# A change to a kernel

A Trainium2 kernel in raw Bass. Each change is traced through the code before it is run; then its result is given, and at the end why.

## The inputs

From the reference program:

~~~python
D_MODEL = 1024
BATCH = 1
SEQ = 2048
DEPTH = 2
DEC_BATCH = 8
DEC_SEQ = 16
PAST_LEN = 128
CHUNK = 64
N_PAST_CHUNKS = 8
PAST_BAND = N_PAST_CHUNKS * CHUNK
BAND = (N_PAST_CHUNKS + 1) * CHUNK
MIX_WIDTH = 3 * D_MODEL // 4
X_WIDTH = D_MODEL // 4
D_INNER = MIX_WIDTH + X_WIDTH
HD_A = 64
H_A = MIX_WIDTH // HD_A
REL_CLIP = 128
DK_B = 128
DV_B = 128
H_B = MIX_WIDTH // DK_B
H_X = 4
HD_X = X_WIDTH // H_X
N_MEM = 256
N_MIXERS = 2
N_A = (DEPTH + 1) // 2
N_B = DEPTH // 2
D_PROJ = 3 * MIX_WIDTH + X_WIDTH + D_INNER
EPS = 1e-6
NEG = -1e30
F32 = jnp.float32
kernel_name = 'hybrid_streaming_encoder_step'
_drawn_inputs = setup_inputs
def setup_inputs(seed: int = 0) -> dict:
    key = jax.random.key(seed)
    ks = jax.random.split(key, 18)
    band_len = min(PAST_BAND, PAST_LEN)
    def nrm(k, shape, s=1.0):
        return s * jax.random.normal(k, shape, F32)
    return {
        'x_prompt': nrm(ks[0], (BATCH, SEQ, D_MODEL)),
        'x_sample': nrm(ks[1], (DEC_BATCH, DEC_SEQ, D_MODEL)),
        'cache_a_k': nrm(ks[2], (N_A, DEC_BATCH, band_len, H_A, HD_A)),
        'cache_a_v': nrm(ks[3], (N_A, DEC_BATCH, band_len, H_A, HD_A)),
        'state_b': nrm(ks[4], (N_B, DEC_BATCH, H_B, DK_B, DV_B), 0.3),
        'cache_mem_k': nrm(ks[5], (DEPTH, DEC_BATCH, N_MEM, H_X, HD_X)),
        'cache_mem_v': nrm(ks[6], (DEPTH, DEC_BATCH, N_MEM, H_X, HD_X)),
        'mem_prompt': nrm(ks[7], (BATCH, N_MEM, D_MODEL)),
        'ln_g': 1.0 + nrm(ks[8], (DEPTH, D_MODEL), 0.02),
        'w_in': nrm(ks[9], (DEPTH, D_MODEL, D_PROJ), D_MODEL ** -0.5),
        'w_out': nrm(ks[10], (DEPTH, D_INNER, D_MODEL), D_INNER ** -0.5),
        'rel_bias_table': nrm(ks[11], (N_A, H_A, 2 * REL_CLIP + 1), 0.5),
        'lower_bounds': nrm(ks[12], (N_B, MIX_WIDTH)),
        'hgrn_norm_g': 1.0 + nrm(ks[13], (N_B, MIX_WIDTH), 0.02),
        'mem_norm_g': 1.0 + nrm(ks[14], (DEPTH, D_MODEL), 0.02),
        'w_mem_kv': nrm(ks[15], (DEPTH, D_MODEL, 2 * X_WIDTH), D_MODEL ** -0.5),
        'final_g': 1.0 + nrm(ks[16], (D_MODEL,), 0.02),
    }
def setup_inputs(seed=0):
    import zlib
    import numpy as np
    out = dict(_drawn_inputs(seed))
    spreads = {}
    factors = {'hgrn_norm_g': 6.024, 'mem_norm_g': 2.773, 'final_g': 2.858}
    for name, (base, spread) in spreads.items():
        noise = np.random.default_rng([zlib.crc32(name.encode()), seed]).standard_normal(out[name].shape)
        drawn = base * np.exp(spread * noise) if base else spread * noise
        out[name] = __import__('jax').numpy.asarray(drawn.astype(out[name].dtype))
    for name, factor in factors.items():
        out[name] = (out[name] * factor).astype(out[name].dtype)
    return out
~~~

## The kernel

This version passes the check below. Parts that the changes do not touch are left out, as marked.

~~~python
from contextlib import ExitStack
import concourse.bass as bass
from concourse import mybir
F32 = mybir.dt.float32
F32R = mybir.dt.float32r
U32 = mybir.dt.uint32
ALU = mybir.AluOpType
ACT = mybir.ActivationFunctionType
AX_X = mybir.AxisListType.X
P = 128
D = 1024
KD = D // P
# ... lines 13 to 32 left out
PASSES, TERMS, WPAIRS = NT // 4, 7, NG // 2
STEPS = TERMS * WPAIRS
ORDER = [0, 1, 2] + list(range(GG // 2, NG // 2)) + list(range(3, GG // 2))
def place(step):
    p, r = divmod(step, STEPS)
# ... lines 38 to 44 left out
def wait(eng, sem, value):
    if not (isinstance(value, int) and value <= 0):
        eng.wait_ge(sem, value)
def counted(eng, value):
    return value if isinstance(value, int) else eng.to_reg(value)
def sweep(eng, first, last, per, body):
# ... lines 51 to 53 left out
    if n > 1:
        with eng.Fori(1, n) as i:
# ... lines 56 to 82 left out
class Ahead:
# ... lines 84 to 88 left out
    def wait(self, eng):
        eng.wait_ge(self.sem, 16 * len(self.loads))
class Keep:
# ... lines 92 to 102 left out
    def widen(self, eng, ext, ext_row, h):
        eng.wait_ge(self.s_row, 16)
        eng.dma_start(ext[h:h + 1], ext_row[h:h + 1].unsqueeze(1).to_broadcast([1, P, 768])).then_inc(self.s_ext, 16)
class Early:
# ... lines 107 to 132 left out
    def left(self, eng, s_stx):
        eng.wait_ge(self.s_ko, 16 * 5)
        eng.wait_ge(self.s_last, 16)
        for i in range(2):
            eng.wait_ge(s_stx[i], 16 * (NT // 2))
# ... lines 138 to 189 left out
class Sample:
    STEPS = 4
    def __init__(self, sem, sb, far):
        self.ins = sb("sm_in", [P, 4, MIX])
# ... lines 194 to 239 left out
class Halves:
    SLOTS = TERMS + 2
    SUMS = {0: ((0, 0), (1, 1), ALU.add), 2: ((1, 0), (0, 0), ALU.subtract), 4: ((0, 1), (1, 1), ALU.subtract),
            5: ((0, 0), (0, 1), ALU.add), 6: ((1, 0), (1, 1), ALU.add)}
    PLAIN = {1: (0, 0), 3: (1, 1)}
    def __init__(self, nc, sem, l):
        self.nc, self.l = nc, l
        self.sum, self.hi, self.lo = {}, {}, {}
        self.s_raw, self.s_hi, self.s_lo, self.s_add = (sem(f"x{l}_{n}") for n in ("raw", "hi", "lo", "add"))
# ... lines 249 to 266 left out
    def source(self, p, j):
        if p == 0:
            return self.raw0[self.PLAIN[j]][:] if j in self.PLAIN else self.of(self.sum, p, j)
        return self.of(self.sum, p, j) if j == 0 else {1: self.raw[0, 0], 2: self.raw[1, 0], 3: self.raw[1, 1],
                                                       4: self.raw[0, 1], 5: self.raw[0, 0], 6: self.spare}[j]
    MADE = {0: {0: 1, 2: 2, 4: 3, 5: 4, 6: 5}, 1: {0: 1, 6: 2, 2: 3, 5: 4, 4: 5}}
    def add(self, nc, dve, p, j):
        a, b, op = self.SUMS[j]
        raw = self.raw if p else self.raw0
        if p:
            dve.wait_ge(self.s_add, 5 * p + self.MADE[1][j] - 1)
            if j == 5:
                dve.wait_ge(self.s_lo, TERMS * p + 2)
        nc.vector.tensor_tensor(self.source(p, j), raw[a][:], raw[b][:], op).then_inc(self.s_add, 1)
    def high(self, nc, act, p, j):
        if j in self.SUMS:
            act.wait_ge(self.s_add, 5 * p + self.MADE[min(p, 1)][j])
        nc.scalar.copy(self.of(self.hi, p, j), self.source(p, j)).then_inc(self.s_hi, 1)
    def low(self, nc, dve, p, j):
        dve.wait_ge(self.s_hi, TERMS * p + j + 1)
        nc.vector.tensor_tensor(self.of(self.lo, p, j), self.source(p, j), self.of(self.hi, p, j).bitcast(F32),
                                ALU.subtract).then_inc(self.s_lo, 1)
class Terms:
    SUMS = {0: ((0, 0), (1, 1), ALU.add), 1: ((1, 0), (1, 1), ALU.add), 3: ((0, 0), (0, 1), ALU.add),
            5: ((1, 0), (0, 0), ALU.subtract), 6: ((0, 1), (1, 1), ALU.subtract)}
    PLAIN = {2: (1, 1), 4: (0, 0)}
# ... lines 293 to 298 stand in the diff
        self.s_w = [sem.software(f"pj{l}_w{i}") for i in range(2)]
        self.s_dve, self.s_pool, self.s_hi, self.s_lo, self.s_mm = (sem(f"pj{l}_{n}") for n in ("wdve", "wpool", "wh", "wl", "mm"))
        self.s_tst = {j: sem(f"pj{l}_tst{j}") for j in range(TERMS)}
        self.s_tld = [sem(f"pj{l}_tld{j}") for j in range(TERMS)]
    def raws(self, buf, ahead):
        self.raw.append(buf)
        self.first.append(ahead)
        ahead.loads = [(buf[:], self.pairs[ORDER[len(self.raw) - 1]])]
    def term(self, j, sb, shadowed):
        l = self.l
        self.hi[j] = sb(f"pj{l}_wh{j}", [P, 4, P], F32R)
        with ExitStack() as shadow:
            self.sum[j] = shadowed(shadow)(f"pj{l}_wt{j}", [P, 4, P])
        self.lo[j] = sb(f"pj{l}_wl{j}", [P, 4, P], F32R)
    def raw_of(self, c, at):
        r, k = at
        return self.raw[c % 2][:, 4 * k:4 * k + 4, r * P:(r + 1) * P]
    def source(self, step):
        p, c, j = place(step)
        return self.raw_of(c, self.PLAIN[j]) if p == 0 and j in self.PLAIN else self.sum[j][:]
    def loaded(self, eng, c):
        if c < 2:
            self.first[c].wait(eng)
        else:
            eng.wait_ge(self.s_w[c % 2], 16 * (c // 2))
    def summed(self, eng, c, j):
        if j in self.ON_DVE:
            eng.wait_ge(self.s_dve, len(self.ON_DVE) * c + self.ON_DVE.index(j) + 1)
        else:
            eng.wait_ge(self.s_pool, len(self.ON_POOL) * c + self.ON_POOL.index(j) + 1)
    def add(self, nc, eng, step):
        _, c, j = place(step)
# ... lines 331 to 342 stand in the diff
    def fetch(self, sp, step):
        p, c, j = place(step)
        sp.wait_ge(self.s_mm, step - TERMS + 1)
        if p == 1:
            sp.wait_ge(self.s_tst[j], 16 * (c + 1))
        sp.dma_start(self.sum[j][:], self.tsum[c, j]).then_inc(self.s_tld[j], 16)
    def high(self, nc, act, step):
        p, c, j = place(step)
        if p > 0:
            act.wait_ge(self.s_tld[j], 16 * ((p - 1) * WPAIRS + c + 1))
        elif j in self.PLAIN:
            self.loaded(act, c)
            wait(act, self.s_mm, step - TERMS + 1)
        else:
            self.summed(act, c, j)
# ... lines 358 to 364 stand in the diff
                                       in1=self.hi[j][:].bitcast(F32), op0=ALU.mult, op1=ALU.subtract).then_inc(self.s_lo, 1)
class Room:
    WIDE = 2 * (HALF + SHALF)
    def outs(self, l, sb):
        self.out = [sb(f"pj{l}_out{i}", [P, 2, self.WIDE]) for i in range(2)]
        self.sig = sb(f"pj{l}_sig", [P, 2, self.WIDE])
    def sums(self, l, sb):
        self.ss, self.ms, self.rs = (sb(f"pj{l}_{n}", [P, 4 * (PASSES - 1)]) for n in ("ss", "ms", "rs"))
class Chain:
    def __init__(self, eng, sem):
        self.eng, self.sem, self.n = eng, sem, 0
    def __call__(self, ins):
        self.n += 1
        ins.then_inc(self.sem, 1)
        self.eng.wait_ge(self.sem, self.n)
def hybrid_encoder(nc, x_prompt, x_sample, cache_a_k, cache_a_v, state_b, cache_mem_k, cache_mem_v, mem_prompt,
                   ln_g, w_in, w_out, rel_bias_table, lower_bounds, hgrn_norm_g, mem_norm_g, w_mem_kv, final_g,
                   y_prompt, y_sample, a_k_prompt, a_v_prompt, b_state_prompt, mem_k_prompt, mem_v_prompt,
                   a_k_sample, a_v_sample, b_state_sample):
    top = ExitStack()
    with top, nc.allow_non_contiguous_dma(reason="channel vectors onto partitions, and the small bias table"):
        def dram(name, shape):
# ... lines 387 to 481 left out
def begin(nc, sem, sb_in, ps_in, v, x, w, x_of, keep):
# ... lines 483 to 509 left out
    with ExitStack() as ctx:
# ... lines 511 to 518 left out
        TP = [[ps(f"bg_tp{i}{h}", [P, 512]) for h in range(2)] for i in range(2)]
        KV = [ps(f"bg_kv{i}", [P, 512]) for i in range(4)]
        with nc.Block() as block:
# ... lines 522 to 570 left out
            def _(act):
# ... lines 572 to 592 left out
                for s in range(S_ALL):
# ... lines 594 to 598 left out
                    if s == LAST:
                        act.wait_ge(x.s_raw, x.evacuated)
                        for j in range(4):
                            x.high(nc, act, 0, j)
                            w.high(nc, act, j)
                            if j == 0:
                                values(0)
                        x.high(nc, act, 0, 4)
                        x.high(nc, act, 0, 5)
# ... lines 608 to 626 left out
            def _(dve):
# ... lines 628 to 651 left out
                for s in range(S_ALL):
# ... lines 653 to 656 left out
                    if is_mem(s):
                        t = mem_rows(s)
                        for h in range(2):
                            dve.wait_ge(s_tp, 2 * s + h + 1)
                            for l in range(DEPTH):
                                nc.vector.tensor_tensor(xT[l][:, 4 * h:4 * h + 4, t * P:(t + 1) * P],
                                                        TP[s % 2][h][:].rearrange("p (k n) -> p k n", n=P),
                                                        g_mem[:, l, 4 * h:4 * h + 4].unsqueeze(2).to_broadcast([P, 4, P]),
                                                        ALU.mult).then_inc(s_xT, 1)
                    else:
                        for h in range(2):
                            dve.wait_ge(s_tp, 2 * s + h + 1)
                            turned = TP[s % 2][h][:].rearrange("p (k n) -> p k n", n=P)
# ... lines 670 to 689 left out
                for j in range(6):
                    x.low(nc, dve, 0, j)
                for j in range(4):
                    w.low(nc, dve, j)
# ... lines 694 to 698 left out
            def _(pe):
                def tile(s):
# ... lines 701 to 706 left out
                    for k in range(KD):
                        ins = nc.tensor.transpose(TP[s % 2][k // 4][:, (k % 4) * P:(k % 4 + 1) * P],
# ... lines 709 to 742 left out
def project(nc, l, sem, ps_in, v, x, w, x_of, proj, keep, room, early, samp, opening):
    ident, g_ln, neg_half = v["ident"], v["g_ln"], v["neg_half"]
    ALL, TILES = PASSES * STEPS, 4 * (PASSES - 1)
    s_cp, s_cb, s_sig, s_post = (sem(f"pj{l}_{n}") for n in ("cp", "cb", "sig", "post"))
    s_mm = w.s_mm
# ... lines 748 to 767 left out
        return step // TERMS
    def before(q):
        p, c = divmod(q, WPAIRS)
        return sum(2 * COUNT[kind_of(i)] * (p + (i < c)) for i in range(WPAIRS))
    def each(q):
        return COUNT[kind_of(q % WPAIRS)]
    def gates_stored(q):
        return 16 * sum(1 + 2 * (i < WPAIRS) for i in range(q) if kind_of(i % WPAIRS) == forget)
    def stored(q):
        return 16 * sum(1 + 2 * (i < WPAIRS) for i in range(q % 2, q + 1, 2))
    with ExitStack() as ctx:
        ps = ps_in(ctx)
        if room is None:
            room, sb = Room(), v["sb_in"](ctx)
            with ExitStack() as shadow:
                room.last = v["sb_in"](shadow)(f"pj{l}_sig_last", [P, 2, room.WIDE])
            room.nat = [sb(f"pj{l}_nat{i}", [P, D]) for i in range(2)]
            room.outs(l, sb)
            room.junk = sb(f"pj{l}_junk", [P, D], mybir.dt.bfloat16)
            room.sums(l, sb)
        WIDE, nat, out, sig, junk, ss, ms, rs = (
            room.WIDE, room.nat, room.out, room.sig, room.junk, room.ss, room.ms, room.rs)
        sigs = [sig] * (PASSES - 1) + [sig if l else room.last]
# ... lines 791 to 797 stand in the diff
            n = x.width(p)
            at = SHALF if p else 0
            return bass.AP(out[q % 2][:].tensor, row * WIDE + (HALF + SHALF if h else at),
                           [[2 * WIDE, P], [WIDE * (step != "across") + (HALF + SHALF - at) * (step != "down"), 2], [1, n]])
        def half(q, row, h):
            return halves(q, row, h, "down")[:, 0]
        def twice(a, n):
            return a.unsqueeze(1).to_broadcast([P, 2, n])
        def row_of(q, row):
            p = q // WPAIRS
            return slice(0, WIDE) if p == 0 else slice(SHALF, SHALF + 2 * HALF)
        if not l:
            opening.stores = [stored(PASSES * WPAIRS - 2 + i) for i in range(2)]
        with nc.Block() as block:
            @block.sync
            def _(sp):
                def store(q):
                    p, c = divmod(q, WPAIRS)
                    if kind_of(c) == plain:
                        sp.wait_ge(s_cb, 4 * q + 4)
                    else:
                        sp.wait_ge(s_post, before(q) + 2 * each(q))
# ... lines 820 to 830 left out
                def load_sample(c, j):
                    tok = slice(SEQ, NTOK)
                    if (c, j) == (1, 2):
# ... lines 834 to 836 left out
                        sp.wait_ge(x.s_lo, TERMS * PASSES)
                        sp.wait_ge(s_tp, TURNED + 2 * TILES)
                        sp.wait_ge(s_mm, STEPS * (PASSES - 1))
# ... lines 840 to 850 left out
                def load_band(c, j):
                    if (c, j) == (2, 2):
                        for i in range(2):
                            sp.wait_ge(s_st[i], stored(WPAIRS - 2 + i))
                        sp.wait_ge(x.s_lo, TERMS * PASSES)
                        sp.wait_ge(s_mm, STEPS * (PASSES - 1))
# ... lines 857 to 867 left out
                else:
                    w.keep(sp, 2)
                    w.keep(sp, 4)
                w.keep(sp, 5)
                w.keep(sp, 6)
                for t in range(ALL + 2 * TERMS):
                    step = t - 1 + TERMS
                    if t >= 1 and STEPS <= step < ALL:
                        w.fetch(sp, step)
                    step = t - 3 + TERMS
                    if t >= 3 and step < STEPS:
                        w.keep(sp, step)
                    if t >= 9 and (t - 9) % TERMS == 0 and pair(t - 9) < PASSES * WPAIRS and not each(pair(t - 9)):
                        store(pair(t - 9))
                    if t >= 11 and (t - 11) % TERMS == 0 and pair(t - 11) < PASSES * WPAIRS and each(pair(t - 11)):
                        store(pair(t - 11))
                    if l and place(t)[0] == PASSES - 1:
                        load_sample(*place(t)[1:])
                    if not l and place(t)[0] == PASSES - 1:
                        load_band(*place(t)[1:])
            @block.gpsimd
            def _(pool):
# ... lines 890 to 896 stand in the diff
                def load_tile(i):
                    if i == 0 and l:
                        pool.wait_ge(s_tp, TURNED)
                    wait(pool, s_tp, TURNED + 2 * (i - 1) if i > 1 else 0)
                    pool.dma_start(nat[i % 2][:], x_of(4 + i)).then_inc(s_in[i % 2], 16)
                if l:
                    early.left(pool, v["s_stx"])
                for j in w.ON_POOL:
                    w.add(nc, pool, j)
                for t in range(ALL):
                    step = t - 1 + TERMS
                    if t >= 1 and step < STEPS and step % TERMS in w.ON_POOL:
                        w.add(nc, pool, step)
                    p, c, j = place(t)
                    if l == 0 and (p, c, j) == (PASSES - 1, 4, 0):
                        pool.wait_ge(s_rs, TILES)
                        pool.wait_ge(s_xn, TILES)
                        pool.wait_ge(s_post, before((PASSES - 1) * WPAIRS))
                        opening.blank(nc)
                    if p == 0 and j == 2 and c + 2 < WPAIRS:
                        load_raw(c + 2)
                    if p < PASSES - 1:
# ... lines 919 to 925 left out
            def _(act):
                def copy(step):
                    q, j = divmod(step, TERMS)
                    n = x.width(q // WPAIRS)
                    act.wait_ge(s_mm, step + 1)
                    if j == 0:
                        if q >= 2:
                            act.wait_ge(s_st[q % 2], stored(q - 2))
                        nc.scalar.copy(halves(q, 0, 0, "both"), twice(BANK[0][:, 0:n], n)).then_inc(s_cp, 1)
                    else:
                        row, h = (1, 0) if j == 1 else (0, 1)
                        nc.scalar.copy(half(q, row, h), BANK[j][:, 0:n]).then_inc(s_cp, 1)
# ... lines 938 to 953 left out
                def evacuate(i, kh):
                    p, r = divmod(i, 4)
                    act.wait_ge(s_tp, TURNED + 2 * i + kh + 1)
                    act.wait_ge(x.s_lo, TERMS * (p + 1))
                    for k in range(4):
                        ins = nc.scalar.mul(x.raw[kh, r // 2][:, k, (r % 2) * P:(r % 2 + 1) * P], TP[:, k * P:(k + 1) * P],
                                            g_ln[:, l, 4 * kh + k:4 * kh + k + 1])
                        ins.then_inc(x.s_raw, 1) if k == 3 else None
                def first_half(n):
                    i, kh = TURNS[n]
                    act.wait_ge(s_tp, n + 1)
                    for k in range(4):
                        ins = nc.scalar.mul(x.raw0[kh, (i - 1) // 2][:, k, place_of(i)], SPACE[n % 8][:, k * P:(k + 1) * P],
                                            g_ln[:, l, 4 * kh + k:4 * kh + k + 1])
                    ins.then_inc(s_rawa, 1)
                if l == 0:
                    w.high(nc, act, 4)
                    act.wait_ge(x.s_raw, x.evacuated)
                    x.high(nc, act, 0, 6)
                    w.high(nc, act, 5)
                    w.high(nc, act, 6)
                else:
                    early.left(act, v["s_stx"])
                    for n in range(len(TURNS)):
# ... lines 978 to 993 stand in the diff
                        w.high(nc, act, step)
                    for row, lag in ((1, 8), (0, 9)):
                        q, r = divmod(t - lag, TERMS)
                        if r == 0 and 0 <= q < PASSES * WPAIRS and each(q):
                            sigmoid(q, row)
                    p, c, j = place(t)
                    if p < PASSES - 1:
                        if c in (1, 3, 5, 7) and j == 1:
                            square(4 * p + c // 2)
                        if c in (2, 4, 6, 8) and j == 3:
                            evacuate(4 * p + c // 2 - 1, 0)
                        if c in (3, 5, 7, 9) and j == 0:
                            evacuate(4 * p + c // 2 - 1, 1)
                        if (c, j) in ((9, 6), (10, 2)):
                            x.high(nc, act, p + 1, c - 9)
                        for at, term in ((2, 2), (3, 3), (4, 4), (5, 5), (6, 6)):
                            if (c, j) == (WPAIRS - 1, at):
                                act.wait_ge(s_mm, STEPS * (p + 1) - TERMS + term - 1)
                                x.high(nc, act, p + 1, term)
                    if l and p == PASSES - 1 and j == 5 and 6 <= c < 6 + samp.STEPS:
                        samp.carry(nc, act, c - 5)
            @block.vector
            def _(dve):
                def combine(step):
                    q, j = divmod(step, TERMS)
                    n = x.width(q // WPAIRS)
                    dve.wait_ge(s_mm, step + 1)
                    if j == 2:
                        dve.wait_ge(s_cp, 3 * q + 2)
                        to, what, op = halves(q, 0, 0, "down"), twice(BANK[2][:, 0:n], n), ALU.add
                    if j == 3:
                        dve.wait_ge(s_cp, 3 * q + 3)
                        dve.wait_ge(s_cb, 4 * q + 1)
                        to, what, op = halves(q, 0, 0, "both"), B52[:, :, 0:n], ALU.subtract
                    if j == 4:
                        dve.wait_ge(s_cb, 4 * q + 2)
                        to, what, op = halves(q, 0, 1, "down"), twice(BANK[4][:, 0:n], n), ALU.add
                    if j == 6:
                        dve.wait_ge(s_cb, 4 * q + 3)
                        to, what, op = halves(q, 0, 0, "both"), B76[:, :, 0:n], ALU.add
# ... lines 1034 to 1046 left out
                def first_half(n):
                    i, kh = TURNS[n]
                    dve.wait_ge(s_tp, n + 1)
                    turned = SPACE[n % 8].rearrange("p (k n) -> p k n", n=P)
                    gain = g_ln[:, l, 4 * kh:4 * kh + 4].unsqueeze(2)
                    if i == 0:
                        for h, at in enumerate((0, HALF)):
                            nc.vector.tensor_tensor(x.raw0[kh, h][:, :, at:at + SHALF], turned[:, :, h * SHALF:(h + 1) * SHALF],
                                                    gain.to_broadcast([P, 4, SHALF]), ALU.mult).then_inc(x.s_raw, 1)
                    else:
                        nc.vector.tensor_tensor(x.raw0[kh, (i - 1) // 2][:, :, place_of(i)], turned, gain.to_broadcast([P, 4, P]), ALU.mult
                                                ).then_inc(x.s_raw, 1)
                if l == 0:
                    w.low(nc, dve, 4)
                    x.add(nc, dve, 0, 6)
                    x.low(nc, dve, 0, 6)
                    w.low(nc, dve, 5)
                    w.low(nc, dve, 6)
                else:
                    early.left(dve, v["s_stx"])
                    for n in (0, 1, 3, 4):
                        first_half(n)
                    dve.wait_ge(x.s_raw, 6)
                    dve.wait_ge(s_rawa, 2)
                    x.add(nc, dve, 0, 0)
                    w.add(nc, dve, 0)
# ... lines 1073 to 1107 stand in the diff
                        w.low(nc, dve, step)
                    for row, lag in ((1, 9), (0, 10)):
                        q, r = divmod(t - lag, TERMS)
                        if r == 0 and 0 <= q < PASSES * WPAIRS and each(q):
                            gated(q, row)
                    p, c, j = place(t)
                    if p < PASSES - 1:
                        i = 4 * p + c // 2
                        if c in (1, 3, 5, 7) and j == 3:
                            dve.wait_ge(s_sq, i + 1)
                            nc.vector.tensor_scalar(ms[:, i:i + 1], ss[:, i:i + 1], 1.0 / D, EPS, ALU.mult, ALU.add).then_inc(s_ms, 1)
                        if c in (1, 3, 5, 7) and j == 6:
                            dve.wait_ge(s_rs, i + 1)
                            nc.vector.tensor_scalar(nat[i % 2][:], nat[i % 2][:], rs[:, i:i + 1], None, ALU.mult).then_inc(s_xn, 1)
                        for at, term in (((9, 4), 0), ((10, 0), 6), ((10, 5), 2), ((11, 5), 5), ((12, 1), 4)):
                            if (c, j) == at:
                                dve.wait_ge(x.s_raw, RAWS + 8 * (p + 1))
                                if l == 0 and p == 0 and term == 0:
                                    dve.wait_ge(keep.s_out, 128)
                                    dve.wait_ge(keep.s_row, 16)
                                x.add(nc, dve, p + 1, term)
                        for at, term in (((10, 2), 0), ((11, 1), 1)):
                            if (c, j) == at:
                                x.low(nc, dve, p + 1, term)
                        for at, term in ((3, 2), (4, 3), (5, 4), (6, 5)):
                            if (c, j) == (WPAIRS - 1, at):
                                x.low(nc, dve, p + 1, term)
                    if 0 < p < PASSES and (c, j) == (0, 0):
                        x.low(nc, dve, p, 6)
                    if l and p == PASSES - 1 and (c, j) == (5, 5):
                        samp.product(nc, dve)
                    if l and p == PASSES - 1 and j == 5 and 6 <= c < 6 + samp.STEPS:
                        samp.step(nc, dve, c - 5)
            @block.tensor
            def _(pe):
                def turn(i, kh):
                    pe.wait_ge(s_xn, i + 1)
                    if i or kh:
                        pe.wait_ge(x.s_raw, RAWS + 2 * i + kh)
                    elif l:
                        pe.wait_ge(x.s_raw, RAWS)
                        pe.wait_ge(s_rawa, len(ON_ACT))
                    for k in range(4):
                        at = (4 * kh + k) * P
                        ins = nc.tensor.transpose(TP[:, k * P:(k + 1) * P], nat[i % 2][:, at:at + P], ident[:])
                    ins.then_inc(s_tp, 1)
                def first_turn(n):
                    i, kh = TURNS[n]
                    pe.wait_ge(early.s_xn, i + 1)
                    if n == 8:
                        pe.wait_ge(x.s_raw, 2)
                    if n == 9:
                        pe.wait_ge(x.s_raw, 3)
                    for k in range(4):
                        at = (4 * kh + k) * P
                        ins = nc.tensor.transpose(SPACE[n % 8][:, k * P:(k + 1) * P], early.x[i][:, at:at + P], ident[:])
                    ins.then_inc(s_tp, 1)
                if l:
                    for n in range(len(TURNS)):
                        first_turn(n)
# ... lines 1168 to 1181 stand in the diff
                    ins.then_inc(s_mm, 1)
                    if p < PASSES - 1 and c in (2, 4, 6, 8) and j in (1, 5):
                        turn(4 * p + c // 2 - 1, j // 4)
class Next:
    MASKED, BLK = 6, P // 4
    def __init__(self, sem, sb):
        self.q, self.f, self.k = (sb(f"hg_{n}", [P, MIX]) for n in ("q", "f", "k"))
        self.vT = sb("hg_vT", [P, MG, P])
        self.gate = sb("hg_gate", [P, KD, P])
        self.xq = sb("hg_xq", [P, 2, P])
        self.masks = sb("hg_masks", [P, self.MASKED, P])
        self.own = sb("hg_own", [P, self.MASKED, self.BLK])
        self.s_ldt, self.s_ldv, self.s_ldq, self.s_ldg = (sem(f"hg_{n}") for n in ("ldt", "ldv", "ldq", "ldg"))
    @staticmethod
    def cols(proj, g, n, t):
        return proj[g:g + n, :, t * P:(t + 1) * P].rearrange("g p n -> p g n")
    def load_values(self, sp, proj, t):
        sp.dma_start(self.vT[:], self.cols(proj, GV, MG, t)).then_inc(self.s_ldv, 16)
    def load_queries(self, sp, proj, t):
        sp.dma_start(self.xq[:], self.cols(proj, GX, 2, t)).then_inc(self.s_ldq, 16)
    def load_tile(self, sp, proj, kgate, t):
        for buf, src in ((self.q, self.cols(proj, GQ, MG, t)), (self.f, self.cols(proj, GK, MG, t)), (self.k, self.cols(kgate, 0, MG, t))):
# ... lines 1204 to 1208 left out
def sample_mix(nc, sem, sb_in, sb_far_in, ps_in, v, o_s, woh, wol, samp, ahead):
# ... lines 1210 to 1222 left out
    with ExitStack() as ctx:
# ... lines 1224 to 1246 left out
        TP = [ps(f"sm_TP{i}", [P, 512]) for i in range(2)]
# ... lines 1248 to 1258 left out
        with nc.Block() as block:
# ... lines 1260 to 1320 left out
            def _(pe):
# ... lines 1322 to 1335 left out
                def six(src, s_done):
                    for c in range(2):
                        for h, hs, at in heads_of(c):
                            ins = nc.tensor.transpose(TP[c][:, at], src[:, hs], ident[:])
                    ins.then_inc(s_done, 1)
                def keys_turn(b):
# ... lines 1342 to 1347 left out
                    for g in range(2):
                        for t in range(2):
                            at = (2 * g + t) * P
                            ins = nc.tensor.transpose(TP[b % 2][:, at:at + P], raw[:, 2 * b + t, g * P:(g + 1) * P], ident[:])
# ... lines 1352 to 1365 left out
                def turn(u):
# ... lines 1367 to 1369 left out
                    for i in range(4):
                        ins = nc.tensor.transpose(TP[u % 2][:, i * P:(i + 1) * P], se[u][:, i * P:(i + 1) * P], ident[:])
# ... lines 1372 to 1528 left out
            def _(act):
                def keys_copy(b):
                    act.wait_ge(s_kt, b + 1)
                    nc.scalar.copy(kT[:, :, 2 * P * b:2 * P * (b + 1)], TP[b % 2][:].rearrange("p (g n) -> p g n", g=2)).then_inc(s_ke, 1)
                def six_copy(dst, s_turned, s_done):
                    act.wait_ge(s_turned, 1)
                    for c in range(2):
                        nc.scalar.copy(dst[:, 384 * c:384 * c + 384], TP[c][:, 0:384]).then_inc(s_done, 1)
# ... lines 1537 to 1540 left out
                def probs(u):
                    act.wait_ge(s_xt, u + 1)
                    nc.scalar.copy(pt[u][:], TP[u % 2][:]).then_inc(s_xp, 1)
# ... lines 1544 to 1583 left out
def prompt_band(nc, l, sem, sb_in, sb_far_in, ps_in, v, early, opening):
# ... lines 1585 to 1606 left out
    with ExitStack() as ctx:
# ... lines 1608 to 1636 left out
        TP = ps("pb_TP", [P, 1024])
# ... lines 1638 to 1680 left out
        with nc.Block() as block:
# ... lines 1682 to 1835 left out
            def _(pe):
# ... lines 1837 to 1903 left out
                def turn(u, h):
                    T, p = step(u)
                    n = tiles_of(T, p)
                    low = low_of(n)
# ... lines 1908 to 1919 left out
                    for i in range(n):
                        at = i * P if i < low else 512 + (i - low) * P
                        ins = nc.tensor.transpose(TP[:, at:at + P], se[u % 2][h][:, i * P:(i + 1) * P], ident[:])
                    if h:
                        at = 512 + (n - low) * P
                        ins = nc.tensor.transpose(TP[:, at:at + P], rb[u % 2][:], ident[:])
# ... lines 1926 to 1974 left out
                def six(src):
                    for g in range(MG):
                        at = (g % 3) * P + 512 * (g // 3)
                        ins = nc.tensor.transpose(TP[:, at:at + P], src(g), ident[:])
# ... lines 1979 to 2044 left out
            def _(dve):
# ... lines 2046 to 2069 left out
                def high(u, h):
                    T, p = step(u)
                    n = tiles_of(T, p)
                    low = low_of(n)
                    dve.wait_ge(s_tp, 2 * u + h + 1)
                    if h:
                        wait(dve, s_gr, u)
                    width = (n - low + h) * P
                    if width:
                        ins = nc.vector.tensor_copy(pt[h][:, low * P:low * P + width], TP[:, 512:512 + width])
                    else:
                        ins = nc.vector.memset(pt[h][:, BAND:BAND + 1], 0.0)
                    ins.then_inc(s_evd, 1)
# ... lines 2083 to 2092 left out
                def values_high(T):
# ... lines 2094 to 2096 left out
                    nc.vector.tensor_copy(vring[:, T % RING, 384:MIX], TP[:, 512:896]).then_inc(s_vd, 1)
                def keys_out_high(n, dst):
                    dve.wait_ge(s_tk, n + 1)
                    nc.vector.tensor_copy(dst[:, 384:MIX], TP[:, 512:896]).then_inc(s_tkd, 1)
# ... lines 2101 to 2117 left out
                def add(job, half):
                    dve.wait_ge(s_op, 2 * job + half + 1)
                    dve.wait_ge(s_ldx[job % 2], 16 * (job // 2 + 1))
                    cs = slice(half * 512, half * 512 + 512)
                    nc.vector.tensor_tensor(xt[job % 2][:, cs], xt[job % 2][:, cs], OP[:], ALU.add).then_inc(s_xadd, 1)
# ... lines 2123 to 2134 left out
                for u in range(U_ALL):
                    T, p = step(u)
                    high(u, 0)
# ... lines 2138 to 2142 left out
                    high(u, 1)
# ... lines 2144 to 2170 left out
            def _(act):
# ... lines 2172 to 2181 left out
                def low(u, h):
                    T, p = step(u)
                    at = low_of(tiles_of(T, p)) * P
                    act.wait_ge(s_tp, 2 * u + h + 1)
                    nc.scalar.copy(pt[h][:, 0:at], TP[:, 0:at]).then_inc(s_eva, 1)
# ... lines 2187 to 2195 left out
                def values_low(T):
# ... lines 2197 to 2199 left out
                    nc.scalar.copy(vring[:, T % RING, 0:384], TP[:, 0:384]).then_inc(s_va, 1)
                def keys_out_low(n, dst):
# ... lines 2202 to 2204 left out
                    nc.scalar.copy(dst[:, 0:384], TP[:, 0:384]).then_inc(s_tka, 1)
# ... lines 2206 to 2225 left out
                for u in range(U_ALL):
                    T, p = step(u)
                    low(u, 0)
# ... lines 2229 to 2232 left out
                    low(u, 1)
# ... lines 2234 to 2247 left out
def prompt_hgrn(nc, l, sem, sb_in, ps_in, v, o_s, woh, wol, ahead):
    ident, proj, mem_kT, mem_v, neg_half = (v[n] for n in ("ident", "proj", "mem_kT", "mem_v", "neg_half"))
    LEVELS, MASKED, STEPS, CHUNKS, LATE, BLK = 8, Next.MASKED, 7, 2 * KD, 11, Next.BLK
# ... lines 2251 to 2256 left out
    s_q1, s_st, s_ca, s_lv, s_cp, s_c6, s_c7, s_full, s_low = (
        sem(f"hg_{n}") for n in ("q1", "st", "ca", "lv", "cp", "c6", "c7", "full", "low"))
# ... lines 2259 to 2265 left out
    with ExitStack() as ctx:
# ... lines 2267 to 2291 left out
        TP = ps("hg_TP", [P, 1024])
# ... lines 2293 to 2316 left out
        with nc.Block() as block:
            @block.sync
            def _(sp):
# ... lines 2320 to 2325 left out
                def load_tile(t):
                    sp.wait_ge(s_lv, LEVELS * (t - 1) + 2)
                    sp.wait_ge(s_st, STEPS * (t - 1) + 1)
                    sp.wait_ge(s_ca, STEPS * (t - 1) + 1)
# ... lines 2330 to 2399 left out
            def _(pe):
# ... lines 2401 to 2415 left out
                def level(t, i):
# ... lines 2417 to 2421 left out
                    else:
                        pe.wait_ge(s_st, STEPS * t + i - 1)
                        pe.wait_ge(s_ca, STEPS * t + i - 1)
# ... lines 2425 to 2442 left out
                def turn_values(t):
# ... lines 2444 to 2449 left out
                    for h in range(MG):
                        at = (h % 3) * P + 512 * (h // 3)
                        ins = nc.tensor.transpose(TP[:, at:at + P], tT[:, h], ident[:])
                    ins.then_inc(s_tv, 1)
                def turn_outputs(job, c):
                    if job:
# ... lines 2456 to 2458 left out
                        for i in range(H3):
                            at = (H3 * c + i) * P
                            ins = nc.tensor.transpose(TP[:, 512 * c + i * P:512 * c + (i + 1) * P], o[:, at:at + P], ident[:])
                    else:
                        for i in range(4):
                            g = GROUPS[4 * c + i]
                            ins = nc.tensor.transpose(TP[:, 512 * c + i * P:512 * c + (i + 1) * P], o_s[:, g * P:(g + 1) * P], ident[:])
# ... lines 2466 to 2491 left out
                def cross_turn(t):
                    pe.wait_ge(s_y, 2 * t + 2)
                    for c in range(2):
                        pe.wait_ge(s_exp, HX * t + HX)
                        for i in range(4):
                            at = 512 * c + i * P
                            ins = nc.tensor.transpose(TP[:, at:at + P], se[:, at:at + P], ident[:])
# ... lines 2499 to 2509 left out
                def turn_keys(t):
                    pe.wait_ge(s_st, STEPS * t + STEPS)
                    pe.wait_ge(s_ca, STEPS * t + STEPS)
# ... lines 2513 to 2515 left out
                    for c in range(2):
                        for h, hs, at in heads_of(c):
                            nc.tensor.transpose(TP[:, 512 * c + at.start:512 * c + at.stop], km[128][:, hs], ident[:])
                        nc.tensor.transpose(TP[:, 512 * c + 384:512 * c + 512], rb[:, 2 * c:2 * c + 2].rearrange("p h n -> p (h n)"),
# ... lines 2520 to 2580 left out
            def _(dve):
# ... lines 2582 to 2597 left out
                def gate(job, c):
# ... lines 2599 to 2601 left out
                    if job == 0:
                        nc.vector.tensor_tensor(y[c][:], TP[:, 512 * c:512 * c + 512], g, ALU.mult).then_inc(s_y, 1)
                        return
                    nc.vector.tensor_tensor(y[c][:, 0:384], TP[:, 512 * c:512 * c + 384], g[:, 0:384], ALU.mult)
# ... lines 2606 to 2612 left out
                def add(job, half):
                    dve.wait_ge(s_op, 2 * job + half + 1)
                    dve.wait_ge(s_ldx[job % 2], 16 * (job // 2 + 1))
                    cs = slice(half * 512, half * 512 + 512)
                    nc.vector.tensor_tensor(xt[job % 2][:, cs], xt[job % 2][:, cs], OP[:], ALU.add).then_inc(s_xadd, 1)
# ... lines 2618 to 2630 left out
                def step(t, i):
                    m = 1 << (i - 1)
                    if i == 1:
                        dve.wait_ge(s_q1, t + 1)
                        wait(dve, s_ca, STEPS * t)
                    else:
                        dve.wait_ge(s_st, STEPS * t + i - 1)
                        dve.wait_ge(s_ca, STEPS * t + i - 1)
# ... lines 2639 to 2733 left out
            def _(act):
                def carry(t, i):
# ... lines 2736 to 2738 left out
                    else:
                        act.wait_ge(s_st, STEPS * t + i - 1)
                        act.wait_ge(s_ca, STEPS * t + i - 1)
                    nc.scalar.copy(two(qm[2 * m], m)[:, :, 0], two(qm[m], m)[:, :, 0])
                    nc.scalar.copy(two(km[2 * m], m)[:, :, 1], two(km[m], m)[:, :, 1]).then_inc(s_ca, 1)
                def values(t):
                    act.wait_ge(s_tv, t + 1)
                    nc.scalar.copy(inat[t % 2][:, 0:384], TP[:, 0:384]).then_inc(s_ia, 1)
                    nc.scalar.copy(inat[t % 2][:, 384:MIX], TP[:, 512:896]).then_inc(s_id, 1)
                def keys(t):
                    for c in range(2):
                        act.wait_ge(s_kn, 2 * t + c + 1)
                        wait(act, s_gm, 2 * t)
                        nc.scalar.copy(knat[:, c], TP[:, 512 * c:512 * c + 512]).then_inc(s_knd if c else s_kna, 1)
                def probs(t):
                    for c in range(2):
                        act.wait_ge(s_xt, 2 * t + c + 1)
                        nc.scalar.copy(pt[:, 512 * c:512 * c + 512], TP[:, 512 * c:512 * c + 512]).then_inc(s_xd if c else s_xa, 1)
# ... lines 2757 to 2847 left out
~~~

## The check

Each version is built for the chip and then run in the instruction-level simulator with its race detector on. The run must end, and the outputs must be finite and agree with the reference within bounds. A version can fail by a data race, a semaphore race, a deadlock, NaN or inf, wrong values, a read of memory that it has not written, or a refusal by the build. The simulator fills memory that was never written with NaN and refuses most reads of bytes that still belong to an earlier tile.

## Change 1, to the kernel above

~~~diff
--- before.py
+++ after.py
@@ -293,6 +293,7 @@
     ON_DVE, ON_POOL = (0, 1, 3), (5, 6)
     def __init__(self, sem, l, w_in, tsum):
         self.l, self.tsum = l, tsum
+        self.whole = 2 * TERMS * l
         self.pairs = w_in[l].rearrange("(k p) (c n) -> c p k n", p=P, n=2 * P)
         self.raw, self.first = [], []
         self.hi, self.lo, self.sum = {}, {}, {}
@@ -331,12 +332,16 @@
         a, b, op = self.SUMS[j]
         self.loaded(eng, c)
         wait(eng, self.s_mm, step - TERMS + 1)
+        if TERMS <= step < self.whole + TERMS:
+            eng.wait_ge(self.s_tst[j], 16 * c)
         on, done = (nc.vector, self.s_dve) if j in self.ON_DVE else (nc.gpsimd, self.s_pool)
         on.tensor_tensor(self.sum[j][:], self.raw_of(c, a), self.raw_of(c, b), op).then_inc(done, 1)
     def keep(self, sp, step):
         _, c, j = place(step)
         if j in self.PLAIN:
             self.loaded(sp, c)
+            if TERMS <= step < self.whole + TERMS:
+                sp.wait_ge(self.s_tst[j], 16 * c)
         else:
             self.summed(sp, c, j)
         sp.dma_start(self.tsum[c, j], self.source(step)).then_inc(self.s_tst[j], 16)
@@ -358,7 +363,7 @@
         nc.scalar.mul(self.hi[j][:], self.source(step), scale_of(c, self.l)).then_inc(self.s_hi, 1)
     def low(self, nc, dve, step):
         p, c, j = place(step)
-        dve.wait_ge(self.s_hi, step + 1)
+        dve.wait_ge(self.s_hi, step + 1 - self.whole)
         if p == 0 and j in self.SUMS:
             dve.wait_ge(self.s_tst[j], 16 * (c + 1))
         nc.vector.scalar_tensor_tensor(out=self.lo[j][:], in0=self.source(step), scalar=scale_of(c, self.l),
@@ -791,7 +796,7 @@
         B1, B3, B4 = (ps(f"pj{l}_acc{i}", [P, 512]) for i in (1, 3, 4))
         B52, B76 = (ps(f"pj{l}_acc{i}", [P, 2, 512]) for i in (52, 76))
         TP = ps(f"pj{l}_tp", [P, 512])
-        SPACE = [B1[:], B3[:], B4[:], B52[:, 0], B52[:, 1], B76[:, 0], B76[:, 1], TP[:]]
+        SPACE = [B76[:, 0], B76[:, 1], B1[:], B52[:, 1], B4[:], B52[:, 0], TP[:], B3[:]]
         BANK = [B1[:], B52[:, 1], B4[:], B52[:, 0], B3[:], B76[:, 1], B76[:, 0]]
         def halves(q, row, h, step):
             p = q // WPAIRS
@@ -890,7 +895,10 @@
                 def load_raw(c):
                     pool.wait_ge(w.s_dve, len(w.ON_DVE) * (c - 1))
                     pool.wait_ge(w.s_pool, len(w.ON_POOL) * (c - 1))
-                    pool.wait_ge(w.s_lo, TERMS * (c - 2) + 5)
+                    if TERMS * (c - 2) < w.whole:
+                        pool.wait_ge(w.s_mm, TERMS * (c - 2) + 5)
+                    else:
+                        pool.wait_ge(w.s_lo, TERMS * (c - 2) + 5 - w.whole)
                     for j in w.PLAIN:
                         pool.wait_ge(w.s_tst[j], 16 * (c - 1))
                     pool.dma_start(w.raw[c % 2][:], w.pairs[ORDER[c]]).then_inc(w.s_w[c % 2], 16)
@@ -978,16 +986,17 @@
                         if TURNS[n] in ON_ACT:
                             first_half(n)
                     act.wait_ge(s_rawa, len(ON_ACT))
-                    for j in range(TERMS):
-                        x.high(nc, act, 0, j)
-                        w.high(nc, act, j)
+                    x.high(nc, act, 0, 0)
+                    x.high(nc, act, 0, 1)
                 for t in range(ALL + 2 * TERMS):
                     if l == 0 and STEPS <= t < STEPS + TERMS * HA and t % TERMS == 2:
                         keep.widen(act, v["ext"], v["ext_row"], (t - STEPS) // TERMS)
                     if t >= 1 and t - 1 < ALL and (t - 1) % TERMS in (0, 1, 3):
                         copy(t - 1)
+                    if l and 1 < t < TERMS:
+                        x.high(nc, act, 0, t)
                     step = t - 2 + TERMS
-                    if t >= 2 and step < STEPS:
+                    if t >= 2 and w.whole <= step < STEPS:
                         w.high(nc, act, step)
                     step = t - 3 + TERMS
                     if STEPS <= step < ALL:
@@ -1073,35 +1082,24 @@
                     first_half(6)
                     first_half(8)
                     w.add(nc, dve, 1)
-                    w.add(nc, dve, 3)
-                    x.low(nc, dve, 0, 0)
                     dve.wait_ge(x.s_raw, 8)
                     dve.wait_ge(s_rawa, len(ON_ACT))
                     x.add(nc, dve, 0, 2)
-                    w.low(nc, dve, 0)
-                    x.low(nc, dve, 0, 1)
-                    w.low(nc, dve, 1)
-                    x.low(nc, dve, 0, 2)
+                    w.add(nc, dve, 3)
                     x.add(nc, dve, 0, 4)
-                    w.low(nc, dve, 2)
-                    x.low(nc, dve, 0, 3)
-                    w.low(nc, dve, 3)
                     x.add(nc, dve, 0, 5)
-                    x.low(nc, dve, 0, 4)
-                    w.low(nc, dve, 4)
                     x.add(nc, dve, 0, 6)
-                    x.low(nc, dve, 0, 5)
-                    w.low(nc, dve, 5)
-                    x.low(nc, dve, 0, 6)
-                    w.low(nc, dve, 6)
                 for t in range(ALL + 2 * TERMS):
                     if t >= 1 and t - 1 < ALL and (t - 1) % TERMS in (2, 3, 4, 6):
                         combine(t - 1)
                     step = t - 1 + TERMS
                     if t >= 1 and step < STEPS and step % TERMS in w.ON_DVE:
                         w.add(nc, dve, step)
+                    if l and TERMS <= t + 1 < 2 * TERMS:
+                        dve.wait_ge(s_mm, t + 2 - TERMS)
+                        x.low(nc, dve, 0, t + 1 - TERMS)
                     step = t - 5 + TERMS
-                    if t >= 5 and step < STEPS:
+                    if t >= 5 and w.whole <= step < STEPS:
                         w.low(nc, dve, step)
                     step = t - 4 + TERMS
                     if STEPS <= step < ALL:
@@ -1168,14 +1166,26 @@
                 for step in range(ALL):
                     p, c, j = place(step)
                     q, n = pair(step), x.width(p)
-                    pe.wait_ge(w.s_lo, step + 1)
-                    if c == 0:
-                        pe.wait_ge(x.s_lo, TERMS * p + j + 1)
+                    if step < w.whole:
+                        if j in w.PLAIN:
+                            w.loaded(pe, c)
+                        else:
+                            w.summed(pe, c, j)
+                        if c == 0 and j in x.SUMS:
+                            pe.wait_ge(x.s_add, x.MADE[0][j])
+                    else:
+                        pe.wait_ge(w.s_lo, step + 1 - w.whole)
+                        if c == (w.whole // TERMS if p == 0 else 0):
+                            pe.wait_ge(x.s_lo, TERMS * p + j + 1)
                     if j == 0 or j == 3:
                         wait(pe, s_cp, 3 * (q - 1) + (1 if j == 0 else 3))
                     if q and j:
                         pe.wait_ge(s_cb, 4 * (q - 1) + (2, 1, 2, 3, 4, 4)[j - 1])
                     for k in range(4):
+                        if step < w.whole:
+                            ins = nc.tensor.matmul(BANK[j][:, 0:n], w.source(step)[:, k], x.source(0, j)[:, k],
+                                                   start=(k == 0), stop=(k == 3))
+                            continue
                         for i, (a, y) in enumerate(((w.hi, x.hi), (w.lo, x.hi), (w.hi, x.lo))):
                             ins = nc.tensor.matmul(BANK[j][:, 0:n], a[j][:, k], x.of(y, p, j)[:, k],
                                                    start=(k == 0 and i == 0), stop=(k == 3 and i == 2))
~~~

### Trace

1. Diff in order.
   - `Terms.__init__`: adds `whole = 2 * TERMS * l`, which is 0 for layer 0 and 14 for layer 1.
   - `add` and `keep`: a wait on `s_tst[j] >= 16 * c` for steps 7 to 20 of layer 1.
   - `low`: `s_hi` threshold lowered by `whole`.
   - `SPACE`: the eight PSUM areas reordered.
   - `load_raw`: waits `s_mm` instead of `s_lo` for pairs that run whole.
   - ACT: `x.high` 0 and 1 before the loop, 2 to 6 at t = 2..6; `w.high` from step 14.
   - DVE: the early `x.low` and `w.low` are removed; `w.add` 3 moves; `x.low(0, t + 1 - TERMS)` runs at t = 6..12 behind `s_mm >= t + 2 - TERMS`; `w.low` starts at step 14.
   - PE: steps 0 to 13 become one fp32 matmul per k, of `w.source(step)` by `x.source(0, j)`.

2. Layer 0. With `whole = 0`, `TERMS <= step < TERMS` is empty, every threshold is unchanged, and `step < w.whole` is never true. `c == (w.whole // TERMS if p == 0 else 0)` is c == 0 as before. Layer 0 is unaffected.

3. Counts of `s_hi` and `s_lo` in layer 1. The first `w.high` is at t = 9, step 14, and makes `s_hi` 1; `low(14)` waits 14 + 1 - 14 = 1. PE step 14 waits `s_lo >= 1`. The last step keeps the same offset. At step 14 + j, c = 2 = 14 // 7, so PE waits `x.s_lo >= j + 1`. The counts agree.

4. `SPACE` against `BANK`. Does step 0 overwrite a bank that still holds an unread transpose? BANK[0] is B1, now SPACE[2]. `x.add(nc, dve, 0, 0)` follows `dve.wait_ge(s_rawa, 2)` and `x.s_raw >= 6`. DVE's `for n in (0, 1, 3, 4)` gives those six raw increments if two of the four are i == 0, so turns 0 to 5 are out. PE step 0 waits `s_add >= 1`. Steps 1, 2 and 3 use B52[1], B4 and B52[0], which are SPACE[3], [4] and [5]. Steps 4, 5 and 6 use B3, B76[1] and B76[0]; they are SPACE[7] and the reused [1] and [0]. Step 4 waits `s_add >= 3`, and that sum comes after `x.s_raw >= 8` and the full `s_rawa`. Every bank is evacuated before its first matmul.

5. Plain x terms 1 and 3 have no wait in the new PE branch. They read `raw0[0,0]` and `raw0[1,1]`, the two operands of sum 0, whose finish PE met at step 0. Closed by `x.MADE[0][0]`.

6. Weight raws. `load_raw(2)` overwrites raw[0]. Its readers are three DVE adds, two Pool adds, the plain stores, and now PE steps 2 and 4. Pool waits `s_dve >= 3`, `s_pool >= 2`, `s_tst >= 16` and `s_mm >= 5`. Step 4 is the fifth matmul group, so PE is covered. `load_raw(3)` waits `s_mm >= 12`, and step 11 is c = 1, j = 4. `load_raw(4)` is back on `s_lo >= 14 + 5 - 14 = 5`, which is `low(18)`, the second plain term of c = 2. Covered.

7. Weight sums. `Terms.term` takes `sum[j]` inside `with ExitStack() as shadow` and takes `lo[j]`, of the same shape, after that block has closed. That layout points to lo standing on sum, and agrees with `low` waiting for `s_tst`, the store that reads sum, before it writes. With no low for c = 0 and 1, the next writer of `sum[j]` is `add(7 + j)`. It waits `s_mm >= j + 1` and `s_tst[j] >= 16`; `add(14 + j)` waits `s_mm >= 8 + j` and 32. `low(14)` waits 48 and follows `add(14)` through `high`. No reader of sum is left behind.

8. Deadlock through the new waits. DVE `add(14)` at t = 8 needs `keep(7)`, which SP issues at its t = 3. SP's first `store` comes at t = 9 or later. Pool `add(12)` at t = 6 needs only `keep(5)`, ahead of SP's loop. `load_raw(3)` at Pool t = 9 follows adds 12 and 13. No cycle shows.

9. x sources. PE reads `x.source(0, j)` at step j and again at step 7 + j, because `whole` covers two pairs and the operand does not depend on c. Which wait keeps the source intact until the second read? For j in `x.SUMS` the source is `of(self.sum, 0, j)`. The writer to examine is `x.low(0, j)`, which fills `of(self.lo, 0, j)`.

10. By hand: DVE t = 6 gives j = 0 with wait `s_mm >= 1`; t = 8 gives j = 2 with `s_mm >= 3`; t = 12 gives j = 6 with `s_mm >= 7`. Each asks only for step j. DVE had already met at least 5 at t = 6, from `combine(4)`, so the inserted wait adds little. Step 7, the second reader of sum 0, needs count 8. Nothing DVE has passed at t = 6 reaches it: `combine(4)` gives 5 and `add(11)` does not exist, since 4 is plain. At t = 8 DVE has passed `s_mm >= 8` in `add(14)`, yet sum 2's second reader is step 9, count 10. At t = 12, `combine(11)` gives 12 while sum 6's second reader is step 13, count 14.

11. Do lo and sum share bytes in `Halves`? The allocation in lines 249 to 266 is left out. The printed use fits sharing. `low` is an elementwise subtract whose output can replace its first input. The removed block always ran `x.low` without later readers of the sum. The new code guards `x.low` by `s_mm`, a guard with no purpose unless low destroys what the matmul reads. `Terms`, the sibling class, visibly uses the shadow form. If the bytes are shared, `x.low(0, 0)` on DVE overwrites sum 0 while PE may be at step 7 reading it, with no semaphore between them. The Trainium skill's overview says engines run in parallel and synchronise only through semaphores.

12. Later reuse of x. `evacuate(0, 0)` waits `x.s_lo >= 7`, which no longer covers PE's direct reads of raw0. It also waits `s_tp >= TURNED + 1`, from a transpose issued after step 15, and the TensorE page states that matmuls complete in program order. The plain terms therefore close; the sums of step 10 do not.

13. Other points. The fp32 matmul reads legal SBUF operands with fp32 PSUM output, start on k == 0 and stop on k == 3. `scale_of(c, l)` is not applied on whole steps; its body is left out, so its value for layer 1 pairs 0 and 1 stays undecided.

14. Weighing. Semaphore counts, banks, raw reuse and weight sums hold. The exposed place is `dve.wait_ge(s_mm, t + 2 - TERMS)`: it covers the first of two pairs that read the unsplit x sum, and the in-place low can meet the second read unordered. The forecast is a data race between DVE and PE on the x sums of layer 1; the undecided part is the hidden allocation in `Halves`.

Verdict before the run: it fails with a data race (chance of passing: 24 in 100).

### Result

The version failed with a data race.

~~~text
RaceCondition: Single-core race (core 0)
WRITE(x1_lo0) without proper synchronization with prior op READ(x1_sum0) which is PE instruction #8994, but this WRITE is only synchronized with PE instructions through #8985.
Prior Instruction I-26338 :  PE Matmult wait:S[pj1_cp]>=1 out=[dt.float32@pj1_acc1_set:[[512, 128], [1, 320]]] in=[dt.float32@x1_sum0_set:[[1280, 128], [1, 320]], dt.float32@pj1_wt0_set:[[512, 128], [1, 128]]] start_tensor_calc=True stop_tensor_calc=False tile_size=(128, 128) tile_position=(0, 0) 
Current Instruction I-24283 : DVE TensorTensor wait:S[x1_hi]>=1 out=[dt.float32r@x1_lo0_set:[[1280, 128], [1, 1280]]] in=[dt.float32@x1_sum0_set:[[1280, 128], [1, 1280]], dt.float32@x1_hi0_set:[[1280, 128], [1, 1280]]] op=AluOpType.subtract  update:S[x1_lo]++1
~~~

## Trying a fix

Steps 10 and 11 found this: the WRITE of `x1_lo0` is `x.low(nc, dve, 0, 0)`, and PE #8994, reading `x1_sum0` behind `pj1_cp` >= 1, belongs to step 7. DVE is synchronised only through #8985. Each low needs the count of step 7 + j.

~~~diff
--- before.py
+++ after.py
@@ -1097,5 +1097,5 @@
                         w.add(nc, dve, step)
                     if l and TERMS <= t + 1 < 2 * TERMS:
-                        dve.wait_ge(s_mm, t + 2 - TERMS)
+                        dve.wait_ge(s_mm, t + 2)
                         x.low(nc, dve, 0, t + 1 - TERMS)
                     step = t - 5 + TERMS
~~~

At t = 6 to 12 the low of term t - 6 now follows step t + 1, its last whole reader. The seventh low also puts `evacuate` behind step 13. No cycle shows: step 13 needs `s_cb` >= 4 from `combine(6)`, done at t = 7, and its weight sum from Pool. The first split low comes after the wait. The left-out body of `scale_of` could still hide wrong values, and left-out allocations another race. Chance of passing: 80 in 100.

The patched version passed the check.

The pass confirms that `dve.wait_ge(s_mm, t + 2)` closes the reported race and that no deadlock follows here; the patched version was not run on a chip. It cures the fault. In the failing version DVE had met an `s_mm` count of 5 at t = 6, from `combine(4)`, and of t at t = 7 to 12, from a `combine` or, at t = 8 and 9, from `w.add`. The wait now asks for t + 2. That each low needs the count of step 7 + j is shown only where lo stands on the sum; for the plain terms 1 and 3, whose source is in `raw0`, the lines that place lo are left out.

## Why change 1 failed

The deciding rule is that an in-place rewrite must be ordered after the last read of the old bytes, on whatever engine. It comes from the message, and the Trainium skill's overview supports it: engines synchronise only through semaphores. Before the change PE read only hi and lo terms, behind `x.s_lo`, so no matmul read a sum that its low could overwrite. A chip could multiply partly overwritten sums (not run).

The trace in hindsight. The forecast before the first run was right, and step 10 decided it. Step 12 is false in saying the wait "no longer covers PE's direct reads of raw0": in the failing version the seventh x low comes at t = 12, after `combine(11)` has met 12, and the plain reads end at steps 8 and 10, counts 9 and 11. Step 4's order of turns and step 11's shared bytes rested on left-out lines; the message settles the sharing for lo0 and sum0. The patched version keeps the PE lines and passes, so step 13's doubt about scaling is settled for this check.

To carry over. When a change adds a later read of a buffer that is rewritten in place, check that the rewrite is ordered after the last read of the old bytes, by its own wait or by an earlier one, and not only after the first read.
